# Layer A start-up: deeper weight prefetch through borrowed SBUF, x loads placed in the weight stream, and a re-timed build of h

A Trainium2 kernel in Tile, reviewed for correctness before it was run.

## The reference

~~~python
import math, functools
import jax, jax.numpy as jnp
from jax import lax
import numpy as np
D_MODEL = 1024
BATCH = 1
SEQ = 128
DEPTH = 2
DEC_BATCH = 1
DEC_SEQ = 512
PAST_LEN = 128
GRID_W = 64
N_MIXERS = 2
N_A_LAYERS = (DEPTH + 1) // 2
N_B_LAYERS = DEPTH // 2
EXPAND = 2
E_WIDTH = EXPAND * D_MODEL
CHUNK_A = 128
G_A = 8
H_B = 8
D_K = 128
D_V = E_WIDTH // H_B
KW = H_B * D_K
VW = H_B * D_V
CONV_K = 5
CHUNK_B = 64
B_IN_WIDTH = 2 * KW + 2 * VW + 4 * H_B
DEEPNORM_ALPHA = (2.0 * DEPTH) ** 0.25
DEEPNORM_BETA = (8.0 * DEPTH) ** -0.25
LN_EPS = 1e-6
POS_BASE = 10000.0
kernel_name = "hybrid_gmlp_deltanet_diffusion_step"
def layer_norm(x, g, b):
    xf = x.astype(jnp.float32)
    mu = jnp.mean(xf, axis=-1, keepdims=True)
    var = jnp.mean(jnp.square(xf - mu), axis=-1, keepdims=True)
    return ((xf - mu) * lax.rsqrt(var + LN_EPS) * g.astype(jnp.float32) + b.astype(jnp.float32)).astype(x.dtype)
def l2norm(x):
    return x * lax.rsqrt(jnp.sum(jnp.square(x), axis=-1, keepdims=True) + LN_EPS)
def sincos_1d(pos, dim):
    omega = 1.0 / (POS_BASE ** (jnp.arange(dim // 2, dtype=jnp.float32) / (dim // 2)))
    ang = pos.astype(jnp.float32)[:, None] * omega[None, :]
    return jnp.concatenate([jnp.sin(ang), jnp.cos(ang)], axis=-1)
def grid_pos_embed(n_tokens):
    rows = n_tokens // GRID_W
    e_row = sincos_1d(jnp.arange(rows), D_MODEL // 2)
    e_col = sincos_1d(jnp.arange(GRID_W), D_MODEL // 2)
    emb = jnp.concatenate([
        jnp.broadcast_to(e_row[:, None, :], (rows, GRID_W, D_MODEL // 2)),
        jnp.broadcast_to(e_col[None, :, :], (rows, GRID_W, D_MODEL // 2))], axis=-1)
    return emb.reshape(rows * GRID_W, D_MODEL)
def adaln(cond, w, b):
    mod = jax.nn.silu(cond) @ w + b
    return jnp.split(mod[:, None, :], 3, axis=-1)
def chunk_mlp_mixer(h, w_in, v_ln_g, v_ln_b, w_s, b_s, w_out):
    B, N, _ = h.shape
    u, v, z = jnp.split(h @ w_in, 3, axis=-1)
    u = jax.nn.gelu(u)
    v = layer_norm(jax.nn.gelu(v), v_ln_g, v_ln_b)
    nc = N // CHUNK_A
    v = v.reshape(B, nc, CHUNK_A, G_A, E_WIDTH // G_A)
    mixed = jnp.einsum('gpq,bcqgd->bcpgd', w_s, v) + b_s.T[None, None, :, :, None]
    mixed = mixed.reshape(B, N, E_WIDTH)
    return (u * mixed * jax.nn.silu(z)) @ w_out
def short_conv(x, w):
    C = x.shape[-1]
    pad = CONV_K // 2
    return lax.conv_general_dilated(
        x, w[:, None, :].astype(x.dtype), window_strides=(1,), padding=[(pad, pad)],
        dimension_numbers=('NWC', 'WIO', 'NWC'), feature_group_count=C)
def gated_delta_chunked(q, k, v, g, beta, s0):
    B, N, H, _ = q.shape
    nc = N // CHUNK_B
    def to_chunks(t):
        t = t.reshape((B, nc, CHUNK_B) + t.shape[2:])
        return jnp.moveaxis(t, 3, 2)
    qc, kc, vc, gc, bc = (to_chunks(t) for t in (q, k, v, g, beta))
    gcum = jnp.cumsum(gc, axis=-1)
    idx = jnp.arange(CHUNK_B)
    tril_strict = idx[:, None] > idx[None, :]
    tril_incl = idx[:, None] >= idx[None, :]
    diff = gcum[..., :, None] - gcum[..., None, :]
    decay = jnp.exp(jnp.where(tril_incl, diff, -jnp.inf))
    kb = kc * bc[..., None]
    A = jnp.where(tril_strict, jnp.einsum('bnhid,bnhjd->bnhij', kb, kc) * decay, 0.0)
    lhs = A + jnp.eye(CHUNK_B, dtype=A.dtype)
    rhs = jnp.concatenate([vc * bc[..., None], kb * jnp.exp(gcum)[..., None]], axis=-1)
    sol = lax.linalg.triangular_solve(lhs, rhs, left_side=True, lower=True)
    u_c, w_c = sol[..., :D_V], sol[..., D_V:]
    qk = jnp.where(tril_incl, jnp.einsum('bnhid,bnhjd->bnhij', qc, kc) * decay, 0.0)
    q_dec = qc * jnp.exp(gcum)[..., None]
    k_dec = kc * jnp.exp(gcum[..., -1:] - gcum)[..., None]
    g_last = jnp.exp(gcum[..., -1])
    def step(S, xs):
        qk_i, qd_i, kd_i, u_i, w_i, gl_i = xs
        v_new = u_i - jnp.einsum('bhcd,bhde->bhce', w_i, S)
        o = jnp.einsum('bhcd,bhde->bhce', qd_i, S) + jnp.einsum('bhij,bhje->bhie', qk_i, v_new)
        S = S * gl_i[..., None, None] + jnp.einsum('bhcd,bhce->bhde', kd_i, v_new)
        return S, o
    xs = tuple(jnp.moveaxis(t, 1, 0) for t in (qk, q_dec, k_dec, u_c, w_c, g_last))
    s_fin, o = lax.scan(step, s0, xs)
    o = jnp.moveaxis(jnp.moveaxis(o, 0, 1), 3, 2).reshape(B, N, H, D_V)
    return o, s_fin
def delta_mixer(h, s0_f, s0_b, w_in, conv_w, A_log, dt_bias, norm_g, w_out):
    B, N, _ = h.shape
    proj = h @ w_in
    qkv, z, ab = jnp.split(proj, [2 * KW + VW, 2 * KW + 2 * VW], axis=-1)
    qkv = jax.nn.silu(short_conv(qkv, conv_w)).astype(jnp.float32)
    q, k, v = jnp.split(qkv, [KW, 2 * KW], axis=-1)
    q = l2norm(q.reshape(B, N, H_B, D_K)) * (D_K ** -0.5)
    k = l2norm(k.reshape(B, N, H_B, D_K))
    v = v.reshape(B, N, H_B, D_V)
    ab = ab.astype(jnp.float32).reshape(B, N, 2, 2, H_B)
    g = -jnp.exp(A_log.astype(jnp.float32)) * jax.nn.softplus(ab[:, :, 0] + dt_bias.astype(jnp.float32))
    beta = jax.nn.sigmoid(ab[:, :, 1])
    o_f, s_f = gated_delta_chunked(q, k, v, g[:, :, 0], beta[:, :, 0], s0_f.astype(jnp.float32))
    flip = lambda t: jnp.flip(t, axis=1)
    o_b, s_b = gated_delta_chunked(flip(q), flip(k), flip(v), flip(g[:, :, 1]), flip(beta[:, :, 1]),
                                   s0_b.astype(jnp.float32))
    o = o_f + flip(o_b)
    o = o * lax.rsqrt(jnp.mean(jnp.square(o), axis=-1, keepdims=True) + LN_EPS) * norm_g.astype(jnp.float32)
    y = o.reshape(B, N, VW).astype(h.dtype) * jax.nn.silu(z)
    return y @ w_out, s_f.astype(h.dtype), s_b.astype(h.dtype)
def run_trunk(x, cond, init_states, w_ada, b_ada, ln_g, ln_b,
              a_w_in, a_ln_g, a_ln_b, a_w_s, a_b_s, a_w_out,
              b_w_in, b_conv_w, b_A_log, b_dt_bias, b_norm_g, b_w_out):
    finals = []
    for i in range(DEPTH):
        shift, scale, gate = adaln(cond, w_ada[i], b_ada[i])
        h = x * (1.0 + scale) + shift
        j = i // N_MIXERS
        if i % N_MIXERS == 0:
            y = chunk_mlp_mixer(h, a_w_in[j], a_ln_g[j], a_ln_b[j], a_w_s[j], a_b_s[j], a_w_out[j])
        else:
            y, s_f, s_b = delta_mixer(h, init_states[:, j, 0], init_states[:, j, 1], b_w_in[j], b_conv_w[j],
                                      b_A_log[j], b_dt_bias[j], b_norm_g[j], b_w_out[j])
            finals.append(jnp.stack([s_f, s_b], axis=1))
        x = layer_norm(DEEPNORM_ALPHA * x + gate * y, ln_g[i], ln_b[i])
    return x, jnp.stack(finals, axis=1)
def setup_inputs(seed: int = 0) -> dict:
    key = jax.random.key(seed)
    ks = jax.random.split(key, 24)
    nrm = lambda k, shape, s: jax.random.normal(k, shape, jnp.float32) * s
    dt = jnp.exp(jax.random.uniform(ks[20], (N_B_LAYERS, 2, H_B), jnp.float32,
                                    math.log(1e-3), math.log(1e-1)))
    return {
        "x_prompt": nrm(ks[0], (BATCH, SEQ, D_MODEL), 1.0),
        "x_sample": nrm(ks[1], (DEC_BATCH, DEC_SEQ, D_MODEL), 1.0),
        "state_delta": nrm(ks[2], (DEC_BATCH, N_B_LAYERS, 2, H_B, D_K, D_V), 0.1),
        "c": nrm(ks[3], (DEC_BATCH, D_MODEL), 1.0),
        "c_ctx": nrm(ks[4], (D_MODEL,), 1.0),
        "w_ada": nrm(ks[5], (DEPTH, D_MODEL, 3 * D_MODEL), D_MODEL ** -0.5),
        "b_ada": nrm(ks[6], (DEPTH, 3 * D_MODEL), 0.02),
        "ln_g": 1.0 + nrm(ks[7], (DEPTH, D_MODEL), 0.02),
        "ln_b": nrm(ks[8], (DEPTH, D_MODEL), 0.02),
        "a_w_in": nrm(ks[9], (N_A_LAYERS, D_MODEL, 3 * E_WIDTH), D_MODEL ** -0.5),
        "a_ln_g": 1.0 + nrm(ks[10], (N_A_LAYERS, E_WIDTH), 0.02),
        "a_ln_b": nrm(ks[11], (N_A_LAYERS, E_WIDTH), 0.02),
        "a_w_s": nrm(ks[12], (N_A_LAYERS, G_A, CHUNK_A, CHUNK_A), CHUNK_A ** -0.5),
        "a_b_s": 1.0 + nrm(ks[13], (N_A_LAYERS, G_A, CHUNK_A), 0.02),
        "a_w_out": nrm(ks[14], (N_A_LAYERS, E_WIDTH, D_MODEL), DEEPNORM_BETA * E_WIDTH ** -0.5),
        "b_w_in": nrm(ks[15], (N_B_LAYERS, D_MODEL, B_IN_WIDTH), D_MODEL ** -0.5),
        "b_conv_w": nrm(ks[16], (N_B_LAYERS, CONV_K, 2 * KW + VW), CONV_K ** -0.5),
        "b_A_log": jnp.log(jax.random.uniform(ks[17], (N_B_LAYERS, 2, H_B), jnp.float32, 1.0, 16.0)),
        "b_dt_bias": dt + jnp.log(-jnp.expm1(-dt)),
        "b_norm_g": 1.0 + nrm(ks[18], (N_B_LAYERS, D_V), 0.02),
        "b_w_out": nrm(ks[19], (N_B_LAYERS, VW, D_MODEL), DEEPNORM_BETA * VW ** -0.5),
    }
def reference(x_prompt, x_sample, state_delta, c, c_ctx, w_ada, b_ada, ln_g, ln_b,
              a_w_in, a_ln_g, a_ln_b, a_w_s, a_b_s, a_w_out,
              b_w_in, b_conv_w, b_A_log, b_dt_bias, b_norm_g, b_w_out):
    trunk = functools.partial(run_trunk, w_ada=w_ada, b_ada=b_ada, ln_g=ln_g, ln_b=ln_b,
                              a_w_in=a_w_in, a_ln_g=a_ln_g, a_ln_b=a_ln_b, a_w_s=a_w_s, a_b_s=a_b_s,
                              a_w_out=a_w_out, b_w_in=b_w_in, b_conv_w=b_conv_w, b_A_log=b_A_log,
                              b_dt_bias=b_dt_bias, b_norm_g=b_norm_g, b_w_out=b_w_out)
    zero_states = jnp.zeros((x_prompt.shape[0], N_B_LAYERS, 2, H_B, D_K, D_V), x_prompt.dtype)
    y_prompt, new_state_delta = trunk(x_prompt, c_ctx[None, :], zero_states)
    x_lat = x_sample + grid_pos_embed(x_sample.shape[1]).astype(x_sample.dtype)[None]
    y_sample, _ = trunk(x_lat, c, state_delta)
    return (y_prompt, y_sample, new_state_delta)
_first_inputs = setup_inputs
def setup_inputs(seed=0):
    import zlib
    import numpy as np
    out = dict(_first_inputs(seed))
    spreads = {}
    factors = {'state_delta': 4.034, 'a_ln_g': 8.0, 'a_ln_b': 8.0, 'a_b_s': 8.0, 'b_norm_g': 8.0}
    for name, (base, spread) in spreads.items():
        noise = np.random.default_rng([zlib.crc32(name.encode()), seed]).standard_normal(out[name].shape)
        drawn = base * np.exp(spread * noise) if base else spread * noise
        out[name] = __import__('jax').numpy.asarray(drawn.astype(out[name].dtype))
    for name, factor in factors.items():
        out[name] = (out[name] * factor).astype(out[name].dtype)
    return out
_narrow_inputs = setup_inputs
def setup_inputs(seed=0):
    out = dict(_narrow_inputs(seed))
    wider = {'a_ln_g': 3.7, 'a_ln_b': 3.45, 'a_b_s': 3.52, 'b_norm_g': 4.04}
    for name, times in wider.items():
        mean = out[name].mean()
        out[name] = (mean + times * (out[name] - mean)).astype(out[name].dtype)
    return out
_drawn_inputs = setup_inputs
def setup_inputs(seed=0):
    import zlib
    import numpy as np
    out = dict(_drawn_inputs(seed))
    spreads = {}
    factors = {}
    for name, (base, spread) in spreads.items():
        noise = np.random.default_rng([zlib.crc32(name.encode()), seed]).standard_normal(out[name].shape)
        drawn = base * np.exp(spread * noise) if base else spread * noise
        out[name] = __import__('jax').numpy.asarray(drawn.astype(out[name].dtype))
    for name, factor in factors.items():
        out[name] = (out[name] * factor).astype(out[name].dtype)
    return out
~~~

## The kernel before

This version passed the check below.

Parts that the change does not touch are left out, as marked.

~~~python
import contextlib
import concourse.bass as bass
import concourse.tile as tile
from concourse import mybir
F32 = mybir.dt.float32
F32R = mybir.dt.float32r
F16 = mybir.dt.float16
AF = mybir.ActivationFunctionType
ALU = mybir.AluOpType
PSUM = bass.MemoryType.PSUM
P = 128
D = 1024
E = 2048
KC = D // P
EC = E // P
NPR = 128
NSA = 512
NT = NPR + NSA
TT = NT // P
HALF = NT // 2
H = 8
DV = 256
CONV = 5
PADN = NT + 2
LN_EPS = 1e-6
ALPHA = (2.0 * 2) ** 0.25
GA = 0.7978845608028654
GB = 0.044715
LV = 7
COUNT = {"pp": 2, "pt": 3, "px": 1, "ps": 2}
WHERE = ("pp", "pp", "pt", "pt", "pt"), ("px", "ps", "ps", "pp", "pp", "pt")
RAWS = 3
HIS = 2
RESW = 3
OSB, OYB = 2, 8
NORMSPLIT = 640
MANUAL = {mybir.EngineType.PE, mybir.EngineType.SP}
OB = 8
AB, A16B, TUB, YB, NB, GB_ = (1, 1), (1, 2), (1, 2), (1, 2), (1, 1), (2, 4)
GROUPS = (0,), (1, 4), (2, 3)
KVB = 4
SCAN = (0.0, 1.0)
STEPS = ((0, 0), (0, 1)), ((1, 0), (4, 1)), ((2, 0), (3, 1)), ((3, 0), (2, 1)), ((4, 0), (1, 1))
RB, SB = 4, 4
NORM_LEN = 1.0
CONV_AT, CONV_LEN, POST_AT, POST_LEN, NORM_AT, GATE_AT, GATE_STEP = 1.0, 1.0, 2.0, 1.0, 0.4, 1.5, 0.6
CAT, CLEN = 0.0, 0.9
CSTEP = CLEN / 40 * 4
EARLY = 2
TAIL, LEFT = 6, 768
TAILA, LOA = 6, (0, 1)
VLO = 0, 1, 2
FLAG = 2
NFIRST, AHEAD0, XAHEAD, GSQ = 9, 10, 4, 3
HAT = 0, 2
VACT = 0, 2
GATES = (-1.9, -1.75)
GE = (-1.75, -1.3), (-1.3, -0.6)
GRB = 6
KLEN = 1.5
CFIRST = 0, .9
GWHO = 0, 2, 0, 1
NSPLIT = 4
SPLIT_AT = (1, 2)
def f32(ap):
    return ap.bitcast(F32)
def tok(c):
    s = 0 if c == 0 else 2 + c * P
    return slice(s, s + P)
ZW, ZPOS = (1, 2, 3, 4, 5, 6, 6, 6), 0
START = 2, 0.3, 1
PIECES = {"scan": 24, "chunk": 40, "norm_o": 4, "gate_z": 4, "conv": 8, "post_k": 13,
          "post_q": 7, "post_v": 5, "gates": 7, "gates_e": 26, "residual": 16}
def stages():
    n = 6
    parts = []
    for w in range(-2, H + 1):
        at = lambda d: 0 <= w + d < H
        add = lambda f, arg, t0, t1, k=None: parts.append((f, arg, k or PIECES[f], w + t0, w + t1))
        slots = [("head", w + 2, q) for q in range(4) if at(2)]
        slots[ZPOS:ZPOS] = [("z", h, q) for h in range(H) if ZW[h] == w for q in (4, 5)]
        start = START[w + 2] if w + 2 < len(START) else 0
        wide = (n - start) / len(slots) if slots else 0
        for i, (kind, h, q) in enumerate(slots):
            i = start + i * wide
# ... lines 86 to 95 left out
        if 0 <= w - RESW < 4:
            add("residual", (w - RESW,), 0, 1)
        if at(0):
            add("scan", (w,), *SCAN)
        if at(1):
            for i, cs in enumerate(GROUPS):
                c0, c1 = CFIRST if w < 0 else (CAT, CAT + CLEN)
                step = (c1 - c0) / CLEN * CSTEP
                add("chunk", (w + 1, cs), c0 + i * step, c1 + i * step)
        if at(-1):
            add("norm_o", (w - 1,), NORM_AT / n, (NORM_AT + NORM_LEN) / n)
            for j in range(2):
                add("gate_z", (w - 1, 4 + j), (GATE_AT + GATE_STEP * j) / n, (GATE_AT + 0.5 + GATE_STEP * j) / n)
    return parts
def turns(parts):
    return sorted((f + (k + 0.5) / n * (t - f), i) for i, (_, _, n, f, t) in enumerate(parts)
                  for k in range(n))
class Stream:
    def __init__(self, k, pool, raws, his, lo_engines):
        self.k, self.pool, self.raws, self.his = k, pool, raws, his
        self.lo_engines = lo_engines
        self.items, self.raw, self.parts, self.size, self.at = [], [], [], [], 0
        self.first, self.ahead, self.late = [], raws, {}
        self.split_ahead = his
        self.lo_at = {}
    def add(self, ap, split=True):
        self.items.append((ap, split))
    def load_to(self, last):
        k, nc = self.k, self.k.nc
        while len(self.raw) < min(last, len(self.items)):
            ap, split = self.items[len(self.raw)]
            size = 1
            for d in ap.shape[1:]:
                size *= d
            if len(self.raw) < len(self.first):
                w = self.first[len(self.raw)]
            else:
                w = k.t(self.pool, [P, D], F32, "wraw", bufs=self.raws)
            dst = w[:, 0:size]
            if len(ap.shape) == 3:
                dst = dst.rearrange("p (a b) -> p a b", a=ap.shape[1])
            nc.sync.dma_start(dst, ap)
            self.raw.append(w)
            self.size.append(size)
            self.parts.append(None)
    def split_to(self, last):
        for i in range(max(0, self.at - 1), min(last, len(self.raw))):
            if self.items[i][1] and self.parts[i] is None:
                for _ in self.pieces(i, 1):
                    pass
    def pieces(self, i, n):
        if i >= len(self.raw) or not self.items[i][1] or self.parts[i] is not None:
            return
        k = self.k
        if i in self.late:
            hl = self.late[i]()
        else:
            hl = [k.t(self.pool, [P, D], F32R, x, bufs=self.his) for x in ("whi", "wlo")]
        self.parts[i] = hl
        eng = self.lo_at.get(i) or self.lo_engines[i % len(self.lo_engines)]
        m = self.size[i] // n
        for j in range(n):
            sl = slice(j * m, (j + 1) * m)
            k.split(hl[0][:, sl], hl[1][:, sl], self.raw[i][:, sl], eng)
            yield
    def take(self, n=1, lazy=False):
        self.load_to(self.at + self.ahead)
        self.split_to(self.at + (n if lazy else self.split_ahead))
        out = [self.parts[i] or self.raw[i] for i in range(self.at, self.at + n)]
        self.at += n
        return out[0] if n == 1 else out
class Places:
    def __init__(self, **kw):
        self.__dict__.update(kw)
class Trunk:
    def __init__(self, tc, a, o):
        self.tc, self.nc, self.a, self.o = tc, tc.nc, a, o
        self.n = 0
    def name(self, s):
        self.n += 1
        return f"{s}_{self.n}"
    def t(self, pool, shape, dt, tag, bufs=None):
        kw = {} if bufs is None else {"bufs": bufs}
        return pool.tile(shape, dt, tag=tag, name=self.name(tag), **kw)
    def pool(self, name, bufs=1, **kw):
        return self.tc.tile_pool(name=name, bufs=bufs, reuse_waits="tile", **kw)
    def dram(self, shape, name):
        return self.tc.dram_tile(shape, F32, name=self.name(name))
    def split(self, hi, lo, src, e_lo=None):
        self.nc.scalar.copy(hi, src)
        (e_lo or self.nc.vector).tensor_tensor(lo, src, f32(hi), op=ALU.subtract)
    def mm3(self, out, l_hi, l_lo, r_hi, r_lo, start, stop):
        mm = self.nc.tensor.matmul
# ... lines 189 to 195 left out
        ve = self.t(sp, [P, n], F32, f"ve{n}")
        nc.vector.tensor_scalar(ve, var, eps, None, op0=ALU.add)
        r = self.t(sp, [P, n], F32, f"rs{n}")
        nc.gpsimd.tensor_tensor(r, ve, self.mhalf[:, 0:n], op=ALU.pow)
        return r
    def gelu2(self, sp, dst, u, n):
        nc = self.nc
        sq = self.t(sp, [P, 512], F32, "gsq", bufs=GSQ)[:, 0:n]
        nc.scalar.activation(sq, u, AF.Square)
        nc.gpsimd.tensor_scalar(sq, sq, GB, 1.0, op0=ALU.mult, op1=ALU.add)
        nc.vector.tensor_tensor(sq, u, sq, op=ALU.mult)
        nc.scalar.activation(sq, sq, AF.Tanh, scale=GA)
        nc.vector.scalar_tensor_tensor(dst, sq, 1.0, u, op0=ALU.add, op1=ALU.mult)
    def constants(self, cp, keep):
        nc, a, t = self.nc, self.a, self.t
        load = nc.sync.dma_start
        self.cT = t(cp, [P, KC, 2], F32, "cT")
        load(self.cT, a["cT"])
        self.ws.load_to(2)
        self.sel2 = t(cp, [P, 2], F32, "sel2")
        load(self.sel2, a["sel2"])
        b_adaT = t(cp, [P, 2, KC, 2], F32, "badaT")
        load(b_adaT, a["b_adaT"])
        self.posr = self.spare[:, 0:32].rearrange("p (a b) -> p a b", a=4)
        load(self.posr, a["posr"])
        self.posc = self.spare[:, 32:288].rearrange("p (a b) -> p a b", a=4)
        load(self.posc, a["posc"])
        self.sil = t(cp, [P, KC, 32], F32, "sil")
        nc.vector.memset(self.sil, 0.0)
        th = t(cp, [P, KC, 2], F32, "silth")
        nc.scalar.activation(th, self.cT, AF.Tanh, scale=0.5)
        nc.vector.tensor_scalar(th, th, 0.5, 0.5, op0=ALU.mult, op1=ALU.add)
        nc.vector.tensor_tensor(self.sil[:, :, 0:2], th, self.cT, op=ALU.mult)
        self.b_ada1 = t(cp, [P, 2, KC, 2], F32, "bada1")
        nc.vector.tensor_copy(self.b_ada1[:, :, :, 0], b_adaT[:, :, :, 0])
        nc.vector.tensor_scalar(self.b_ada1[:, :, :, 1], b_adaT[:, :, :, 1], 1.0, None, op0=ALU.add)
        self.mhalf = t(keep, [P, 8], F32, "mhalf")
        nc.vector.memset(self.mhalf, -0.5)
        self.st = t(keep, [P, 2, KC, 2, 2], F32, "st")
    def late_constants(self, cp):
        nc, a, t = self.nc, self.a, self.t
        self.ident = t(cp, [P, P], F32, "ident")
        nc.sync.dma_start(self.ident, a["ident"])
        self.gate_d = [self.dram([2, D], "gate") for _ in range(2)]
        self.n1 = [self.dram([P, D], "n1") for _ in range(TT)]
        self.x1 = [self.dram([P, D], "x1") for _ in range(TT)]
    def mod_block(self, sp, pp):
        nc, t = self.nc, self.t
        ps = t(pp, [P, 512], F32, "pmod")
        wa = self.ws.take(2)
        for i in range(2):
            w = wa[i].rearrange("p (k n) -> p k n", k=4)
# ... lines 248 to 252 left out
        return m
    def mod_shift_scale(self, sp, pp, layer, kc):
        nc = self.nc
        m = self.mod_block(sp, pp)
        yield
        pt = self.t(pp, [P, 512], F32, "pmod")
        for s in range(2):
            nc.tensor.matmul(pt[:, 2 * s : 2 * s + 2], m[:, s * P : (s + 1) * P], self.sel2, start=True, stop=True)
        for s in range(2):
            nc.vector.tensor_scalar(self.st[:, layer, kc, s, :], pt[:, 2 * s : 2 * s + 2],
                                    self.b_ada1[:, layer, kc, s : s + 1], None, op0=ALU.add)
    def mod_gate(self, sp, pp, layer, blk):
        nc, t = self.nc, self.t
        m = self.mod_block(sp, pp)
        yield
        pg = t(pp, [P, 512], F32, "pmod")
        nc.tensor.matmul(pg[0:2, 0:256], self.sel2, m, start=True, stop=True)
        g = t(sp, [2, 256], F32, "grow")
        cols = slice(blk * 256, (blk + 1) * 256)
        b = t(sp, [2, 256], F32, "gb")
        nc.sync.dma_start(b, self.a["b_adag"][layer : layer + 1, cols].broadcast_to([2, 256]))
        nc.vector.tensor_tensor(g, pg[0:2, 0:256], b, op=ALU.add)
        nc.sync.dma_start(self.gate_d[layer][:, cols], g)
    def make_h(self, sp, pp, kc):
        nc, t = self.nc, self.t
        while len(self.xs) < min(KC, kc + XAHEAD):
            self.xs.append(self.xall[:, len(self.xs) * NT : (len(self.xs) + 1) * NT])
            nc.sync.dma_start(self.xs[-1], self.a["xT"][len(self.xs) - 1])
        x = self.xs[kc]
        yield from self.mod_shift_scale(sp, pp, 0, kc)
        st = self.st[:, 0, kc]
        xs = x[:, NPR:NT].rearrange("p (r c) -> p r c", r=8)
        if kc < 4:
            pos = self.posr[:, kc, :, None].broadcast_to([P, 8, 64])
        else:
            pos = self.posc[:, kc - 4, None, :].broadcast_to([P, 8, 64])
        nc.vector.tensor_tensor(xs, xs, pos, op=ALU.add)
        for c, sl in ((0, slice(0, NPR)), (1, slice(NPR, NT))):
            nc.vector.tensor_scalar(x[:, sl], x[:, sl], st[:, 1, c : c + 1], st[:, 0, c : c + 1],
                                    op0=ALU.mult, op1=ALU.add)
        self.split(self.hT_hi[:, kc, :], self.hT_lo[:, kc, :], x)
    def layer_a(self, py):
        tc, nc, a, t, pool = self.tc, self.nc, self.a, self.t, self.pool
        with pool("a_v") as pv, pool("a_c") as pc:
            early = t(pv, [P, TT, E], F32, "vh").rearrange("p a b -> p (a b)")
            self.xall = early[:, 0 : KC * NT]
            self.ws.first += [early[:, KC * NT + i * D : KC * NT + (i + 1) * D] for i in range(5)]
            wsT = t(pc, [P, 8, P], F32, "wsT")
            bmap = t(pc, [P, EC, P], F32, "bmap")
            glnT = t(pc, [P, EC], F32, "glnT")
            stats = t(pc, [P, TT, 4, 6], F32, "stats")
            with (pool("a_pv", 6, space=PSUM) as ppv, pool("a_pm", 2, space=PSUM) as ppm,
                  pool("a_r") as pr_, pool("a_sv", 3) as ps_):
                lbT = t(pr_, [P, EC], F32, "lbT")
                bs = t(pr_, [P, 8, P], F32, "bs")
                ones = t(pr_, [P, P], F32, "ones")
                self.xs = []
                for blk in range(4):
                    pt = [t(ppv, [P, 512], F32, "pacc") for _ in range(TT)]
                    for kc in range(KC):
                        if (blk, kc) == (0, 0):
                            for _ in self.make_h(ps_, ppm, 0):
                                pass
                        if kc % 2 == 0:
                            w_hi, w_lo = (w.rearrange("p (k n) -> p k n", k=2) for w in self.ws.take())
                        coming = self.make_h(ps_, ppm, kc + 1) if blk == 0 and kc + 1 < KC else iter(())
                        for i in range(TT):
                            if i in HAT:
                                next(coming, None)
                            sl = slice(i * P, (i + 1) * P)
                            self.mm3(pt[i], self.hT_hi[:, kc, sl], self.hT_lo[:, kc, sl],
                                     w_hi[:, kc % 2, :], w_lo[:, kc % 2, :], kc == 0, kc == KC - 1)
                    if blk == 0:
                        vh = t(pv, [P, TT, E], F32, "vh")
                        self.ws.ahead = self.ws.raws
                        nc.sync.dma_start(wsT, a["wsT"])
                        nc.sync.dma_start(glnT, a["a_gT"])
                        nc.sync.dma_start(lbT, a["a_bT"])
                        nc.sync.dma_start(bs, a["a_bs"].rearrange("o (g n) -> o g n", g=8).broadcast_to([P, 8, P]))
                        nc.vector.tensor_scalar(lbT, lbT, 0.25, None, op0=ALU.mult)
                        nc.vector.tensor_scalar(bs, bs, 0.25, None, op0=ALU.mult)
                        nc.vector.memset(ones, 1.0)
                        nc.vector.tensor_scalar(glnT, glnT, 0.25, None, op0=ALU.mult)
                        self.late_constants(self.cp)
                    for i in range(TT):
                        dst = vh[:, i, blk * 512 : (blk + 1) * 512]
                        self.gelu2(ps_, dst, pt[i], 512)
                        nc.vector.bn_stats(stats[:, i, blk, :], dst)
                    if blk == 3:
                        for i in range(TT):
                            mv = t(ps_, [P, 2], F32, "mv")
                            nc.vector.bn_aggr(mv, stats[:, i])
                            r = self.rstd(ps_, mv[:, 1:2], 4.0 * LN_EPS)
                            if i in VACT:
                                nc.scalar.activation(vh[:, i, :], vh[:, i, :], AF.Identity, scale=r,
                                                     bias=self.shift(ps_, mv[:, 0:1], r))
                            else:
                                nc.vector.tensor_scalar(vh[:, i, :], vh[:, i, :], mv[:, 0:1], r,
                                                        op0=ALU.subtract, op1=ALU.mult)
                    if blk == 1:
                        for n in range(2):
                            pr = t(ppm, [P, 512], F32, "pmod")
                            nc.tensor.matmul(pr, ones, wsT[:, 4 * n : 4 * n + 4, :], start=True, stop=True)
                            rs = pr.rearrange("p (g n) -> p g n", g=4)
                            for j in range(8):
                                c = 8 * n + j
                                nc.vector.scalar_tensor_tensor(bmap[:, c, :], rs[:, j // 2, :], lbT[:, c : c + 1],
                                                               bs[:, c // 2, :], op0=ALU.mult, op1=ALU.add)
                y = t(py, [P, EC, NT], F32, "y")
                adas = [(0, KC + b) for b in range(4)] + [(1, b) for b in range(KC + 4)]
                acc = lambda: t(ppv, [P, 512], F32, "pacc")
                for c in range(EC):
                    pu = []
                    for s in range(2):
                        w_hi, w_lo = (w.rearrange("p (k n) -> p k n", k=KC) for w in self.ws.take())
                        for n in range(2):
                            p = acc()
                            for kc in range(KC):
                                sl = slice(n * HALF, (n + 1) * HALF)
                                self.mm3(p[:, 0:HALF], w_hi[:, kc, :], w_lo[:, kc, :],
                                         self.hT_hi[:, kc, sl], self.hT_lo[:, kc, sl], kc == 0, kc == KC - 1)
                            pu.append(p[:, 0:HALF])
                    layer, blk = adas[c]
                    mod = (self.mod_shift_scale(ps_, ppm, layer, blk) if blk < KC
                           else self.mod_gate(ps_, ppm, layer, blk - KC))
                    next(mod)
                    g2 = t(ps_, [P, NT], F32, "xT")
                    th = t(ps_, [P, NT], F32, "thz", bufs=2)
                    for n in range(2):
                        sl = slice(n * HALF, (n + 1) * HALF)
                        self.gelu2(ps_, g2[:, sl], pu[n], HALF)
                        z = pu[2 + n]
                        nc.scalar.activation(th[:, sl], z, AF.Tanh, scale=0.5)
                        nc.vector.scalar_tensor_tensor(th[:, sl], th[:, sl], 1.0, z, op0=ALU.add, op1=ALU.mult)
                    nc.gpsimd.tensor_tensor(g2, g2, th, op=ALU.mult)
                    mx = t(ps_, [P, NT], F32, "mx", bufs=1)
                    for i0, n in ((0, 3), (3, 2)):
                        px = acc()
# ... lines 391 to 397 left out
                    nc.vector.tensor_tensor(y[:, c, :], mx, g2, op=ALU.mult)
                    next(mod, None)
        return y
    def out_phase(self, layer, o):
# ... lines 402 to 405 left out
        for hf in range(2):
            for c in range(2):
                nc.sync.dma_start(gates[hf][:, c, :], self.gate_d[layer][c : c + 1, hf * 512 : (hf + 1) * 512]
                                  .broadcast_to([P, 512]))
        early = []
        for hf in range(2):
            if layer:
                self.ws.lo_engines = [nc.vector]
            pt = [[(slice(512 // n * j, 512 // n * (j + 1)), o.acc(hf, i + j)) for j in range(n)]
                  for i in range(TT) for n in (1 + hf * (i == TT - 1),)]
            def mms(i, kc, ys, w, part):
                sl = slice(i * P, (i + 1) * P)
                for cols, p in part:
                    self.mm3(p[:, 0 : cols.stop - cols.start], ys[0][:, sl], ys[1][:, sl],
                             w[0][:, kc % 2, cols], w[1][:, kc % 2, cols], kc == 0, kc == EC - 1)
            def done(i, cols, p):
                n = cols.stop - cols.start
                at = hf * 512 + cols.start
                res = rt[i][:, at : at + n]
                tmp = t(o.ps, [P, 512], F32, "otmp", bufs=2)[:, 0:n]
                nc.vector.tensor_tensor(tmp, p[:, 0:n], gates[hf][:, min(i, 1), cols], op=ALU.mult)
                eng = nc.vector if hf else nc.gpsimd
                eng.tensor_tensor(res, res, tmp, op=ALU.add)
                if hf:
                    count(i, at, n)
            def count(i, at, n):
                for k in range(at, at + n, 256):
                    nc.vector.bn_stats(stats[:, i, k // 256, :], rt[i][:, k : k + 256])
            tail = 0 if hf == 0 else o.tail
            for kc in range(EC - tail):
                if kc % 2 == 0:
                    w = [x.rearrange("p (k n) -> p k n", k=2) for x in self.ws.take()]
                if hf == 1 and kc == EC - tail - 2 and tail > 4:
                    self.ws.ahead, self.ws.split_ahead = tail // 2 + 1, tail // 2
                ys = early.pop(0) if early else o.get(hf, kc)
                for i in range(TT):
                    mms(i, kc, ys, w, pt[i])
                if hf == 1 and 2 <= kc < 2 + TT:
                    count(kc - 2, 0, 512)
                if hf == 0 and kc < TT:
                    self.load_residual(o, layer, kc, rt[kc])
            if tail:
                w2 = [[x[:, 0:D].rearrange("p (k n) -> p k n", k=2) for x in self.ws.take()] for _ in range(tail // 2)]
                yy = [o.get(hf, kc) for kc in range(EC - tail, EC)]
            if hf == 0:
                self.ws.load_to(self.ws.at + self.ws.ahead)
                self.ws.split_to(self.ws.at + self.ws.split_ahead)
                early = [o.get(1, kc) for kc in range(EARLY)]
            ends = []
            for i in range(TT):
# ... lines 456 to 459 left out
                if hf == 1:
                    mv = t(o.ps, [P, 2], F32, "omv", bufs=2)
                    nc.vector.bn_aggr(mv, stats[:, i])
                    r = self.rstd(o.ps, mv[:, 1:2], LN_EPS)
                    ends.append(o.finish(i, rt[i], mv[:, 0:1], r))
                    next(ends[i], None)
                    if i >= o.lag:
                        next(ends[i - o.lag], None)
            for end in ends:
                next(end, None)
    def shift(self, sp, mean, r):
        nm = self.t(sp, [P, 1], F32, "onm", bufs=2)
# ... lines 472 to 489 left out
    def out_a(self, y):
        nc, a, t = self.nc, self.a, self.t
        lnT = t(self.ca, [P, 2, KC], F32, "lnT")
        nc.sync.dma_start(lnT, a["lnT"])
        gs = t(self.ca, [P, KC, 2], F32, "gs")
        bs = t(self.ca, [P, KC, 2], F32, "bs")
        st = self.st[:, 1]
        nc.vector.tensor_tensor(gs, st[:, :, 1, :], lnT[:, 0, :, None].broadcast_to([P, KC, 2]), op=ALU.mult)
        nc.vector.tensor_tensor(bs, st[:, :, 1, :], lnT[:, 1, :, None].broadcast_to([P, KC, 2]), op=ALU.mult)
        nc.vector.tensor_tensor(bs, bs, st[:, :, 0, :], op=ALU.add)
        with (self.pool("o_pa", 6, space=PSUM) as ppa, self.pool("o_pt", 2, space=PSUM) as pp,
# ... lines 501 to 817 left out
    def chunk(self, h, cs):
# ... lines 819 to 823 left out
        W = 2 * nt * P
# ... lines 825 to 841 left out
        A = t(b1, [P, 2, nt, P], F32, f"A{nt}", bufs=AB[nt - 1])
# ... lines 843 to 846 left out
        M = t(b1, [P, nt, 4, P], F32, f"M{nt}")
# ... lines 848 to 901 left out
        U = U16[:, 0:W].rearrange("p (s t n) -> p s t n", s=2, t=nt)
# ... lines 903 to 914 left out
        T = t(b1, [P, 2, nt, P], F16, f"T16{nt}", bufs=NB[nt - 1])
# ... lines 916 to 933 left out
        G = t(b1, [P, nt, 4, P], F32, f"G{nt}", bufs=GB_[nt - 1])
# ... lines 935 to 943 left out
    def scan(self, h):
# ... lines 945 to 952 left out
        def state(d):
            s = t(b1, [P, DV], F32, "S", bufs=SB)
            nc.sync.dma_start(s, a["state"][d, h])
            return s
        def load(c):
            v = t(b1, [P, DV], F32, "v", bufs=KVB)
            nc.sync.dma_start(v, self.kv_d[h][:, c, P : P + DV])
            return v
        seen = [0] * TT
        def unit(c, d, v):
            S = nxt[d] if c else None
            G = ch[c]
# ... lines 965 to 1012 left out
        for step in STEPS:
            units = []
            for c, d in step:
                kv = load(c) if c else prompt or load(c)
                if c == 0:
                    prompt = kv
                units.append(unit(c, d, kv))
            yield from together(*units)
    def norm_o(self, h):
        nc, t = self.nc, self.t
# ... lines 1023 to 1037 left out
    def project_z(self, h, q):
        nc = self.nc
        if h == H - 2:
            z2 = self.t(self.b1, [P, NT + 6], F32, f"xp{q - 4}")[:, 0:NT]
        else:
            z2 = self.t(self.b1, [P, NT], F32, "z2", bufs=2)
        self.zz[h, q] = z2
        def evac(n, ps):
            dst = z2[:, n * HALF : (n + 1) * HALF]
            nc.scalar.activation(dst, ps[:, 0:HALF], AF.Tanh, scale=0.5)
            nc.vector.scalar_tensor_tensor(dst, dst, 1.0, ps[:, 0:HALF], op0=ALU.add, op1=ALU.mult)
        yield from self.project(evac)
    def gate_z(self, h, q):
        nc, t = self.nc, self.t
        z2, o = self.zz[h, q], self.oo[h]
        j = q - 4
        for c0 in (1, 0):
            p = self.flip(lambda c: o[c][:, j * P : (j + 1) * P], c0)
            yield
            sl = slice(c0 * P, (c0 + p.shape[1]) * P)
            nc.vector.scalar_tensor_tensor(z2[:, sl], p.rearrange("p c n -> p (c n)"), self.ngT[:, j : j + 1],
                                           z2[:, sl], op0=ALU.mult, op1=ALU.mult)
        nc.sync.dma_start(self.y_d[2 * h + j], z2)
        yield
    def out_b(self):
        nc, a, t = self.nc, self.a, self.t
        with self.pool("ob_c") as pc:
            o = Places(pc=pc, ps=pc, tail=TAIL, lag=0)
            o.gate = [(pool, [P, 2, 512], F32, x) for pool, x in ((pc, "gate0"), (self.b1, "M2"))]
            high = lambda: t(self.b1, [P, 2 * NT], F32R, "kq", bufs=3)
            low = lambda n: t(self.b1, [P, n], F32R, "G2", bufs=GB_[1])
            place = lambda: [high(), low(D)]
            for i in range(1, TAIL // 2 - 1):
                self.ws.late[len(self.ws.items) - i] = place
            ln1 = self.ln_rows(pc, 1, "ln1")
            pair, resident = [None], []
            def acc(hf, i):
                return self.bank(WHERE[hf][i], [P, 512])
            def get(hf, kc):
                if kc >= KC and hf == 1:
                    return [x[:, kc - KC, :] for x in resident]
                if kc == KC:
                    resident[:] = [t(self.ph, [P, KC, NT], F32R, x) for x in ("hThi", "hTlo")]
                if kc < KC and kc % 2 == 0:
                    pair[:] = [high()]
                if kc < KC:
                    hi, lo = pair[0][:, kc % 2 * NT : (kc % 2 + 1) * NT], low(NT)
                else:
                    hi, lo = (x[:, kc - KC, :] for x in resident)
                y = t(self.b2, [P, PADN], F32, "cacc")[:, 0:NT]
                nc.sync.dma_start(y, self.y_d[kc])
                self.split(hi, lo, y)
                return hi, lo
            def finish(i, n, mean, r):
                dst = self.o["y_prompt"] if i == 0 else self.o["y_sample"][(i - 1) * P : i * P, :]
                left, right = slice(0, LEFT), slice(LEFT, D)
                x = n[:, left]
                nc.vector.scalar_tensor_tensor(x, x, mean, ln1[:, 0, left], op0=ALU.subtract, op1=ALU.mult)
                nc.vector.scalar_tensor_tensor(x, x, r, ln1[:, 1, left], op0=ALU.mult, op1=ALU.add)
                nc.sync.dma_start(dst[:, left], x)
                nm = self.shift(pc, mean, r)
                x = n[:, right]
                nc.scalar.activation(x, x, AF.Identity, scale=r, bias=nm)
                nc.gpsimd.tensor_tensor(x, x, ln1[:, 0, right], op=ALU.mult)
                nc.gpsimd.tensor_tensor(x, x, ln1[:, 1, right], op=ALU.add)
# ... lines 1103 to 1106 left out
    def stream(self):
        s, a = self.ws, self.a
        def ada(layer, blk):
            for i in range(2):
                s.add(a["w_ada"][layer, blk, i], split=False)
        for kc in range(KC):
            ada(0, kc)
            if kc % 2 == 0:
                s.add(a["w_v"][0, :, kc : kc + 2, :])
        for blk in range(1, 4):
            for kc in range(0, KC, 2):
                s.add(a["w_v"][blk, :, kc : kc + 2, :])
        adas = [(0, KC + b) for b in range(4)] + [(1, b) for b in range(KC + 4)]
        for c in range(EC):
# ... lines 1121 to 1123 left out
        for hf in range(2):
            for kc in range(0, EC, 2):
                s.add(a["a_wo"][hf, :, kc : kc + 2, :])
        for f, arg, *_ in sorted(stages(), key=lambda p: p[3] + 0.5 / p[2] * (p[4] - p[3])):
            if f.startswith("project_"):
                s.add(a["w_b"][arg])
            elif f == "gates":
                s.add(a["w_ab"])
        for hf in range(2):
            for kc in range(0, EC, 2):
                s.add(a["b_wo"][hf, :, kc : kc + 2, :])
    def run(self):
        nc, t, pool = self.nc, self.t, self.pool
        with pool("const") as self.cp, pool("w") as pw, pool("hT") as self.ph:
            self.hT_hi = t(self.ph, [P, KC, NT], F32R, "hThi")
            self.hT_lo = t(self.ph, [P, KC, NT], F32R, "hTlo")
            with pool("a_y") as py, pool("a_k") as self.ca:
                self.ws = Stream(self, pw, RAWS, HIS, [nc.vector, nc.vector, nc.gpsimd])
                self.stream()
                first = t(py, [P, EC, NT], F32, "y").rearrange("p a b -> p (a b)")
                self.ws.first = [first[:, i * D : (i + 1) * D] for i in range(NFIRST)]
                self.ws.ahead = AHEAD0
                self.spare = first[:, NFIRST * D : (NFIRST + 1) * D]
                self.constants(self.ca, self.cp)
                y = self.layer_a(py)
                self.out_a(y)
            self.layer_b()
def trunk(tc, a, o):
    Trunk(tc, a, o).run()
def sincos(pos, dim):
    import numpy as np
    n = np.float32
    omega = n(1.0) / (n(10000.0) ** (np.arange(dim // 2, dtype=n) / n(dim // 2)))
    ang = pos.astype(n)[:, None] * omega.astype(n)[None, :]
    return np.concatenate([np.sin(ang), np.cos(ang)], axis=-1).astype(n)
def layout(i):
    import numpy as np
    c_ = np.ascontiguousarray
    a = {}
    x = np.concatenate([i["x_prompt"][0], i["x_sample"][0]], axis=0)
    a["x"] = c_(x)
    a["xT"] = c_(x.T.reshape(KC, P, NT))
    er, ec = sincos(np.arange(8), 512), sincos(np.arange(64), 512)
    a["posr"] = c_(er.T.reshape(4, P, 8).transpose(1, 0, 2))
    a["posc"] = c_(ec.T.reshape(4, P, 64).transpose(1, 0, 2))
    a["pos"] = c_(np.concatenate([np.repeat(er, 64, axis=0), np.tile(ec, (8, 1))], axis=1))
    cc = np.stack([i["c_ctx"], i["c"][0]], axis=0)
    a["cT"] = c_(cc.T.reshape(KC, P, 2).transpose(1, 0, 2))
    r = np.arange(P)
    a["sel2"] = c_((r[:, None] % 32 == np.arange(2)[None, :]).astype(np.float32))
# ... lines 1174 to 1206 left out
    a["masks"] = c_(np.stack([p > f, p < f, p <= f, p >= f], axis=1).astype(np.float32))
    odd = lambda x, b: x // b % 2
    join = lambda b, m, n: ((m == n) * 1 - ((m // (2 * b) == n // (2 * b)) & (odd(m, b) != odd(n, b)))).astype(np.float16)
    m = join(1, p, f)
    a["wm0"] = c_(np.stack([np.where(p >= f, m, 0), np.where(p <= f, m, 0)], axis=1).astype(np.float16))
    wm = []
    for l in range(1, LV):
        cols = np.argsort(odd(r, 1 << l), kind="stable")
        m = join(1 << l, p, f)[:, cols].reshape(P, 2, 1, 64)
        wm.append(np.concatenate([m, m], axis=2))
    a["wm"] = c_(np.stack(wm, axis=1))
    return a
_OUTS = [("y_prompt", (NPR, D)), ("y_sample", (NSA, D)), ("new_state", (2, H, P, DV))]
def kernel(**inputs):
    import numpy as np
    import concourse.bacc as bacc
    from concourse.bass_utils import run_bass_kernel_spmd
    nc = bacc.Bacc("TRN2", target_bir_lowering=False, num_devices=1)
    arrays, a, o = {}, {}, {}
    for name, v in layout({k: np.asarray(v) for k, v in inputs.items()}).items():
        arrays[f"in_{name}"] = v
        a[name] = nc.dram_tensor(f"in_{name}", v.shape, mybir.dt.from_np(v.dtype), kind="ExternalInput").ap()
    for name, shape in _OUTS:
        o[name] = nc.dram_tensor(f"out_{name}", shape, F32, kind="ExternalOutput").ap()
    with tile.TileContext(nc) as tc:
        trunk(tc, a, o)
    r = run_bass_kernel_spmd(nc, [arrays], core_ids=[0]).results[0]
    return (r["out_y_prompt"].reshape(1, NPR, D), r["out_y_sample"].reshape(1, NSA, D),
            r["out_new_state"].reshape(1, 1, 2, H, P, DV))
~~~

## The change

The change aims to keep DMA and TensorE busy during the first block of layer A. Weight items are prefetched up to fourteen ahead into the still-unused `y` and `vh` tiles, and the nine `y` slices are used again for the rest of the `w_v` weights. Each x slice is loaded just behind its adaLN weights. The `w_v` items of block 0 are split at chosen points, and `h` is built a step earlier, with ScalarE writing the high part straight from x. Small constants move to the ScalarE DMA queue.

~~~diff
--- before.py
+++ after.py
@@ -50,10 +50,9 @@
 TAIL, LEFT = 6, 768
 TAILA, LOA = 6, (0, 1)
 VLO = 0, 1, 2
 FLAG = 2
-NFIRST, AHEAD0, XAHEAD, GSQ = 9, 10, 4, 3
-HAT = 0, 2
+NFIRST, NEARLY, GSQ = 9, 5, 3
 VACT = 0, 2
 GATES = (-1.9, -1.75)
 GE = (-1.75, -1.3), (-1.3, -0.6)
 GRB = 6
@@ -117,14 +116,18 @@
         self.items, self.raw, self.parts, self.size, self.at = [], [], [], [], 0
         self.first, self.ahead, self.late = [], raws, {}
         self.split_ahead = his
         self.lo_at = {}
+        self.before, self.own = {}, set()
     def add(self, ap, split=True):
         self.items.append((ap, split))
     def load_to(self, last):
         k, nc = self.k, self.k.nc
-        while len(self.raw) < min(last, len(self.items)):
+        last = min(last, len(self.items), max(len(self.first), self.at + self.raws))
+        while len(self.raw) < last:
             ap, split = self.items[len(self.raw)]
+            if len(self.raw) in self.before:
+                self.before[len(self.raw)]()
             size = 1
             for d in ap.shape[1:]:
                 size *= d
             if len(self.raw) < len(self.first):
@@ -139,9 +142,9 @@
             self.size.append(size)
             self.parts.append(None)
     def split_to(self, last):
         for i in range(max(0, self.at - 1), min(last, len(self.raw))):
-            if self.items[i][1] and self.parts[i] is None:
+            if self.items[i][1] and self.parts[i] is None and i not in self.own:
                 for _ in self.pieces(i, 1):
                     pass
     def pieces(self, i, n):
         if i >= len(self.raw) or not self.items[i][1] or self.parts[i] is not None:
@@ -158,8 +161,10 @@
             sl = slice(j * m, (j + 1) * m)
             k.split(hl[0][:, sl], hl[1][:, sl], self.raw[i][:, sl], eng)
             yield
     def take(self, n=1, lazy=False):
+        while self.at in self.own:
+            self.at += 1
         self.load_to(self.at + self.ahead)
         self.split_to(self.at + (n if lazy else self.split_ahead))
         out = [self.parts[i] or self.raw[i] for i in range(self.at, self.at + n)]
         self.at += n
@@ -207,20 +212,20 @@
         nc.scalar.activation(sq, sq, AF.Tanh, scale=GA)
         nc.vector.scalar_tensor_tensor(dst, sq, 1.0, u, op0=ALU.add, op1=ALU.mult)
     def constants(self, cp, keep):
         nc, a, t = self.nc, self.a, self.t
-        load = nc.sync.dma_start
+        load = nc.scalar.dma_start
         self.cT = t(cp, [P, KC, 2], F32, "cT")
-        load(self.cT, a["cT"])
-        self.ws.load_to(2)
+        nc.sync.dma_start(self.cT, a["cT"])
         self.sel2 = t(cp, [P, 2], F32, "sel2")
         load(self.sel2, a["sel2"])
         b_adaT = t(cp, [P, 2, KC, 2], F32, "badaT")
         load(b_adaT, a["b_adaT"])
         self.posr = self.spare[:, 0:32].rearrange("p (a b) -> p a b", a=4)
         load(self.posr, a["posr"])
+        self.ws.load_to(self.ws.ahead)
         self.posc = self.spare[:, 32:288].rearrange("p (a b) -> p a b", a=4)
-        load(self.posc, a["posc"])
+        nc.sync.dma_start(self.posc, a["posc"])
         self.sil = t(cp, [P, KC, 32], F32, "sil")
         nc.vector.memset(self.sil, 0.0)
         th = t(cp, [P, KC, 2], F32, "silth")
         nc.scalar.activation(th, self.cT, AF.Tanh, scale=0.5)
@@ -272,32 +277,42 @@
         b = t(sp, [2, 256], F32, "gb")
         nc.sync.dma_start(b, self.a["b_adag"][layer : layer + 1, cols].broadcast_to([2, 256]))
         nc.vector.tensor_tensor(g, pg[0:2, 0:256], b, op=ALU.add)
         nc.sync.dma_start(self.gate_d[layer][:, cols], g)
+    def load_x(self, kc):
+        self.nc.sync.dma_start(self.xall[:, kc * NT : (kc + 1) * NT], self.a["xT"][kc])
     def make_h(self, sp, pp, kc):
         nc, t = self.nc, self.t
-        while len(self.xs) < min(KC, kc + XAHEAD):
-            self.xs.append(self.xall[:, len(self.xs) * NT : (len(self.xs) + 1) * NT])
-            nc.sync.dma_start(self.xs[-1], self.a["xT"][len(self.xs) - 1])
-        x = self.xs[kc]
-        yield from self.mod_shift_scale(sp, pp, 0, kc)
-        st = self.st[:, 0, kc]
+        x = self.xall[:, kc * NT : (kc + 1) * NT]
         xs = x[:, NPR:NT].rearrange("p (r c) -> p r c", r=8)
         if kc < 4:
             pos = self.posr[:, kc, :, None].broadcast_to([P, 8, 64])
         else:
             pos = self.posc[:, kc - 4, None, :].broadcast_to([P, 8, 64])
         nc.vector.tensor_tensor(xs, xs, pos, op=ALU.add)
-        for c, sl in ((0, slice(0, NPR)), (1, slice(NPR, NT))):
-            nc.vector.tensor_scalar(x[:, sl], x[:, sl], st[:, 1, c : c + 1], st[:, 0, c : c + 1],
-                                    op0=ALU.mult, op1=ALU.add)
-        self.split(self.hT_hi[:, kc, :], self.hT_lo[:, kc, :], x)
+        yield from self.mod_shift_scale(sp, pp, 0, kc)
+        st = self.st[:, 0, kc]
+        hi, lo = self.hT_hi[:, kc, :], self.hT_lo[:, kc, :]
+        for c, sl in ((1, slice(NPR, NT)), (0, slice(0, NPR))):
+            scale, bias = st[:, 1, c : c + 1], st[:, 0, c : c + 1]
+            nc.scalar.activation(hi[:, sl], x[:, sl], AF.Identity, scale=scale, bias=bias)
+            h = t(sp, [P, NT], F32, "xT")[:, sl]
+            nc.vector.tensor_scalar(h, x[:, sl], scale, bias, op0=ALU.mult, op1=ALU.add)
+            nc.vector.tensor_tensor(lo[:, sl], h, f32(hi[:, sl]), op=ALU.subtract)
     def layer_a(self, py):
         tc, nc, a, t, pool = self.tc, self.nc, self.a, self.t, self.pool
         with pool("a_v") as pv, pool("a_c") as pc:
             early = t(pv, [P, TT, E], F32, "vh").rearrange("p a b -> p (a b)")
             self.xall = early[:, 0 : KC * NT]
-            self.ws.first += [early[:, KC * NT + i * D : KC * NT + (i + 1) * D] for i in range(5)]
+            ws, fresh = self.ws, self.ws.first
+            ws.first = fresh + [early[:, KC * NT + i * D : KC * NT + (i + 1) * D] for i in range(NEARLY)] + 2 * fresh
+            ws.ahead = NFIRST + NEARLY
+            for kc in range(KC):
+                ws.before[2 * kc + 2 + (kc + 1) // 2] = lambda kc=kc: self.load_x(kc)
+            wv = [2, 7, 12, 17]
+            ws.own.update(wv)
+            ws.lo_at.update((i, nc.vector) for i in wv)
+            self.constants(self.ca, self.cp)
             wsT = t(pc, [P, 8, P], F32, "wsT")
             bmap = t(pc, [P, EC, P], F32, "bmap")
             glnT = t(pc, [P, EC], F32, "glnT")
             stats = t(pc, [P, TT, 4, 6], F32, "stats")
@@ -305,27 +320,34 @@
                   pool("a_r") as pr_, pool("a_sv", 3) as ps_):
                 lbT = t(pr_, [P, EC], F32, "lbT")
                 bs = t(pr_, [P, 8, P], F32, "bs")
                 ones = t(pr_, [P, P], F32, "ones")
-                self.xs = []
+                hs = [self.make_h(ps_, ppm, kc) for kc in range(KC)]
+                turn = {(0, 0): 1, (0, 1): 1}
+                for kc in range(2, KC):
+                    turn[kc - 2, TT - 1] = turn[kc - 1, 1] = kc
                 for blk in range(4):
                     pt = [t(ppv, [P, 512], F32, "pacc") for _ in range(TT)]
                     for kc in range(KC):
                         if (blk, kc) == (0, 0):
-                            for _ in self.make_h(ps_, ppm, 0):
-                                pass
+                            next(hs[0])
+                            list(ws.pieces(wv[0], 2))
+                            next(hs[0], None)
                         if kc % 2 == 0:
-                            w_hi, w_lo = (w.rearrange("p (k n) -> p k n", k=2) for w in self.ws.take())
-                        coming = self.make_h(ps_, ppm, kc + 1) if blk == 0 and kc + 1 < KC else iter(())
+                            w = ws.parts[wv[kc // 2]] if blk == 0 else ws.take()
+                            w_hi, w_lo = (x.rearrange("p (k n) -> p k n", k=2) for x in w)
                         for i in range(TT):
-                            if i in HAT:
-                                next(coming, None)
+                            if blk == 0 and i == 2 and kc % 2 and kc < KC - 1:
+                                list(ws.pieces(wv[(kc + 1) // 2], 2))
+                            if blk == 0 and (kc, i) in turn:
+                                next(hs[turn[kc, i]], None)
                             sl = slice(i * P, (i + 1) * P)
                             self.mm3(pt[i], self.hT_hi[:, kc, sl], self.hT_lo[:, kc, sl],
                                      w_hi[:, kc % 2, :], w_lo[:, kc % 2, :], kc == 0, kc == KC - 1)
                     if blk == 0:
                         vh = t(pv, [P, TT, E], F32, "vh")
-                        self.ws.ahead = self.ws.raws
+                        ws.ahead = NFIRST
+                        ws.load_to(ws.at + ws.ahead)
                         nc.sync.dma_start(wsT, a["wsT"])
                         nc.sync.dma_start(glnT, a["a_gT"])
                         nc.sync.dma_start(lbT, a["a_bT"])
                         nc.sync.dma_start(bs, a["a_bs"].rearrange("o (g n) -> o g n", g=8).broadcast_to([P, 8, P]))
@@ -357,8 +379,9 @@
                             for j in range(8):
                                 c = 8 * n + j
                                 nc.vector.scalar_tensor_tensor(bmap[:, c, :], rs[:, j // 2, :], lbT[:, c : c + 1],
                                                                bs[:, c // 2, :], op0=ALU.mult, op1=ALU.add)
+                ws.ahead = ws.raws
                 y = t(py, [P, EC, NT], F32, "y")
                 adas = [(0, KC + b) for b in range(4)] + [(1, b) for b in range(KC + 4)]
                 acc = lambda: t(ppv, [P, 512], F32, "pacc")
                 for c in range(EC):
@@ -1141,11 +1164,9 @@
                 self.ws = Stream(self, pw, RAWS, HIS, [nc.vector, nc.vector, nc.gpsimd])
                 self.stream()
                 first = t(py, [P, EC, NT], F32, "y").rearrange("p a b -> p (a b)")
                 self.ws.first = [first[:, i * D : (i + 1) * D] for i in range(NFIRST)]
-                self.ws.ahead = AHEAD0
                 self.spare = first[:, NFIRST * D : (NFIRST + 1) * D]
-                self.constants(self.ca, self.cp)
                 y = self.layer_a(py)
                 self.out_a(y)
             self.layer_b()
 def trunk(tc, a, o):
~~~

## The check

The check is the build for the chip, then a run in the instruction-level simulator with its race detector on. The run must end, and the outputs must be finite and agree with the reference within bounds. The ways it can end:

A. it passes
B. a data race: two accesses to the same memory (SBUF, PSUM or DRAM) that nothing orders, a PSUM bank conflict among them
C. a semaphore race: a wait that different increments can meet, or an increment or clear that is not ordered with a wait and can change what the wait sees
D. deadlock or hang: instructions wait on each other for ever, whether the build finds the cycle, the simulator stops, or the run times out
E. NaN or inf turns up in an output or on the way
F. wrong values: finite, but they differ from the reference by more than the check allows
G. a read of memory that was never written or still holds another tile's data, or an access out of bounds
H. the build refuses the kernel: no space, an operand or instruction that the hardware rules do not allow, or a check of the builder such as low-precision accumulation
I. the chip stops the program with an error

## The review, before the run

**Stream ring, the riskiest part.** `stream()` gives this order:
- Items 0–19 are the adaLN pairs, with `w_v` block 0 at 2, 7, 12 and 17. This matches `wv = [2, 7, 12, 17]`.
- Items 20–31 are `w_v` blocks 1–3.

`ws.first = fresh + [early...] + 2 * fresh` has 9 + 5 + 18 = 32 entries. Items 0–8 sit in fresh 0–8 and items 9–13 in `early`. Items 14–22 sit in fresh 0–8, and items 23–31 in fresh 0–8 again. Item j in 14–22 therefore replaces item j−14, while item j in 23–31 replaces item j−9.

During block 0 the code holds `ws.ahead = NFIRST + NEARLY`, which is 14. The new cap in `load_to` is `max(len(self.first), self.at + self.raws)`. That is 32 here, so it limits nothing. The adaLN takes in order:

| take | at | loads | replaces |
|---|---|---|---|
| 1 | 0 | none (0–13 came in `constants`) | – |
| 2 | 3 | 14–16 | 0–2, already read |
| 3 | 5 | 17, 18 | 3, 4, already read |
| 4 | 8 | 19–21 | 5–7, already read (`pieces(7)` at kc 1, i 2; this take at i 4) |
| 5 | 10 | 22, 23 | 8 already read; **14 unread** |
| 6 | 13 | 24–26 | **15, 16, 17 unread** |
| 7 | 15 | 27, 28 | **18, 19 unread** |
| 8 | 18 | 29–31 | **20, 21, 22 unread** |

Item 14 is the second half of the adaLN weights for kc 5. Take 6 reads it after item 23 has landed in the same slice. Item 17 is split at kc 5, i 2, but item 26 was issued over it at kc 3, i 4. The adaLN weights of kc 6 and 7 and the first three items of block 1 go the same way. All nine items 14–22 are replaced before use. `ws.ahead = NFIRST` after block 0 comes too late, because all 32 loads have been issued by then.

Tile orders the accesses in code order: write 14, write 23, then the matmul read. No race is reported. The bytes are written, finite and in the same tile, so no unwritten or stale-tile read is reported either. Every item is 1024 columns, so shapes hide the swap. Shift and scale of three of eight channel blocks, the last quarter of block 0's contraction and three quarters of block 1's all use foreign weights. The error is far beyond fp32-split accuracy.

**x loads.** `ws.before` puts x 0–7 ahead of items 2, 5, 7, 10, 12, 15, 17 and 20. x7 is issued at take 4, and `hs[7]` first reads it at kc 5, i 4. Safe.

**Turns.** `turn` finishes `hs[kc]` at (kc−1, 1), before the matmuls of kc. At most one later generator is half done, so two `pmod` banks suffice.

**`take` skipping `own`.** No adaLN pair straddles an owned index. `pieces` always finds its raw item loaded, so `ws.parts[...]` is filled.

**Tile slots.** `early` has its last reader inside block 0, before the new `vh` is written. The tile under `first` has its last reader at item 31, before the new `y`. `whi`/`wlo` with two buffers, and `xT` with three, are released in code order. Items 32 and 33 go to `wraw` within its three slots. SP waits only on earlier work, so there is no cycle.

**Pools and queues.** `constants` now runs with more pools open, as `late_constants(self.cp)` already did. `nc.scalar.dma_start` is a plain load on a hardware queue.

**Numerics of h.** ScalarE's affine is one fused rounding, as the Trainium skill's "ScalarE: Activation LUTs" states. `h` may round differently on VectorE, but `lo = h - hi` absorbs that. Scale and bias are [P, 1] slices, and `hi` stays F32R as before.

The least trusted place is `+ 2 * fresh` together with `ws.ahead = NFIRST + NEARLY`.

Chances: A 3%, B 2%, C 1%, D 3%, E 1%, F 86%, G 2%, H 2%, I 0%.
Forecast: F.

## The result

The version gave wrong values.

~~~text
output 0 (1, 128, 1024): relative error 8.380e-01 (under 2e-2 is asked for); farthest at (0, 46, 939): -2.758779287338257 for 4.154698848724365
output 1 (1, 512, 1024): relative error 8.588e-01 (under 2e-2 is asked for); farthest at (0, 103, 470): -3.106265068054199 for 4.388891696929932
output 2 (1, 1, 2, 8, 128, 256): relative error 9.877e-01 (under 2e-2 is asked for); farthest at (0, 0, 1, 5, 32, 120): 1.0013105869293213 for 3.367479085922241
~~~

## The repair

A later version passed the same check. Against the failing version:

~~~diff
--- before.py
+++ after.py
@@ -111,25 +111,27 @@
                   for k in range(n))
 class Stream:
     def __init__(self, k, pool, raws, his, lo_engines):
         self.k, self.pool, self.raws, self.his = k, pool, raws, his
         self.lo_engines = lo_engines
         self.items, self.raw, self.parts, self.size, self.at = [], [], [], [], 0
         self.first, self.ahead, self.late = [], raws, {}
         self.split_ahead = his
         self.lo_at = {}
-        self.before, self.own = {}, set()
+        self.before, self.own, self.user = {}, set(), {}
     def add(self, ap, split=True):
         self.items.append((ap, split))
     def load_to(self, last):
         k, nc = self.k, self.k.nc
         last = min(last, len(self.items), max(len(self.first), self.at + self.raws))
         while len(self.raw) < last:
+            if self.user.get(len(self.raw), -1) >= self.at:
+                break
             ap, split = self.items[len(self.raw)]
             if len(self.raw) in self.before:
                 self.before[len(self.raw)]()
             size = 1
             for d in ap.shape[1:]:
                 size *= d
             if len(self.raw) < len(self.first):
                 w = self.first[len(self.raw)]
             else:
@@ -299,18 +301,20 @@
             nc.vector.tensor_scalar(h, x[:, sl], scale, bias, op0=ALU.mult, op1=ALU.add)
             nc.vector.tensor_tensor(lo[:, sl], h, f32(hi[:, sl]), op=ALU.subtract)
     def layer_a(self, py):
         tc, nc, a, t, pool = self.tc, self.nc, self.a, self.t, self.pool
         with pool("a_v") as pv, pool("a_c") as pc:
             early = t(pv, [P, TT, E], F32, "vh").rearrange("p a b -> p (a b)")
             self.xall = early[:, 0 : KC * NT]
             ws, fresh = self.ws, self.ws.first
             ws.first = fresh + [early[:, KC * NT + i * D : KC * NT + (i + 1) * D] for i in range(NEARLY)] + 2 * fresh
+            ws.user = {i: i - (NFIRST + NEARLY if i < 2 * NFIRST + NEARLY else NFIRST)
+                       for i in range(NFIRST + NEARLY, len(ws.first))}
             ws.ahead = NFIRST + NEARLY
             for kc in range(KC):
                 ws.before[2 * kc + 2 + (kc + 1) // 2] = lambda kc=kc: self.load_x(kc)
             wv = [2, 7, 12, 17]
             ws.own.update(wv)
             ws.lo_at.update((i, nc.vector) for i in wv)
             self.constants(self.ca, self.cp)
             wsT = t(pc, [P, 8, P], F32, "wsT")
             bmap = t(pc, [P, EC, P], F32, "bmap")
~~~

## Which parts matter

Each of these was run through the same check:

- only the part of the repair at lines 120 to 120 (from `self.before, self.own = {}, set()`) of the failing version: gave wrong values, as before
- only the part of the repair at lines 308 to 308 (from `ws.ahead = NFIRST + NEARLY`) of the failing version: gave wrong values, as before
- the repair without its part at lines 120 to 120 (from `self.before, self.own = {}, set()`) of the failing version: passed the check
- the repair without its part at lines 127 to 127 (from `ap, split = self.items[len(self.raw)]`) of the failing version: gave wrong values, as before
- the repair without its part at lines 308 to 308 (from `ws.ahead = NFIRST + NEARLY`) of the failing version: gave wrong values, as before

## Why

**The fault.** Two lines of `layer_a` do not fit each other: `ws.first = fresh + [...] + 2 * fresh` and `ws.ahead = NFIRST + NEARLY`.

The list has 9 + 5 + 9 + 9 = 32 places. Items 14–22 take the nine `fresh` places again, 14 items after their first users. Items 23–31 take the same nine places only 9 items after items 14–22. A read-ahead of 14 is safe at the first reuse distance and too deep for the second.

Nothing in `load_to` stops it. The cap `max(len(self.first), self.at + self.raws)` is 32 throughout block 0.

**Order of events.** During block 0, `take` first steps `at` over owned items, then calls `load_to(self.at + self.ahead)`.
- At the take with `at` = 10, the limit is 24. Items 22 and 23 are issued, and 23 goes over item 14.
- At `at` = 13, items 24–26 go over 15–17. The same take then hands out item 14, which already holds item 23.
- At `at` = 15, items 27 and 28 go over 18 and 19. Items 15 and 16 are handed out with the contents of 24 and 25.
- At kc 5, i 2, `ws.pieces(wv[(kc + 1) // 2], 2)` splits item 17, which holds 26.
- At `at` = 18, items 29–31 go over 20–22, and 18 and 19 are handed out with 27 and 28.

So the adaLN weights of kc 5 (second half), kc 6 and kc 7 are `w_v` data. Block 0's last `w_v` item and the first three of block 1 are later `w_v` items. Three of eight channel blocks of `hT` are wrong, and the v, u and z projections of layer A all read `hT`. The damage therefore reaches all three outputs, with relative errors 0.838, 0.859 and 0.988.

The checker reported neither a race nor an unwritten read. Each load and read touches one live tile, Tile orders them as the code does, and the bytes are written. They are simply the wrong item's bytes.

**The repair.** Two parts do the work. `ws.user` records, for each of items 14–31, the item that last held its place. The test `if self.user.get(len(self.raw), -1) >= self.at:` with its `break` holds a load until that item has been taken.

With it, item 23 waits for `at` = 15, and items 24–26 wait for `at` = 18. Items 27 and 28 come with the `load_to` after block 0. Items 29–31 follow one at each of the last three takes of block 1.

Owned items are covered only through `at`. This is enough because item 17 is split at kc 5, i 2, before the take at kc 5, i 4 steps over it. Items 2 and 7 are likewise split before their places are loaded again.

The runs agree. Without the test, or without the map, the values stay wrong. The map alone also fails, since nothing reads it.

The change in `__init__` is not needed: the repair without it passes. `layer_a` sets `ws.user` before `self.constants` makes the first `load_to` call. Alone it changes nothing.

This is a cure, because the load now comes after the last read in code order. The rest of the large change is unaltered in the version that passed.

**Not settled.** No run separates the share of the misread adaLN items from that of the misread `w_v` items, and the exact error figures are not derived here. Starting with a read-ahead of 9 would also respect both reuse distances by count, with less prefetch; not run.

## On a chip

A chip would very likely give the same wrong outputs with no error, because the built program itself puts the later load before the read and the semaphores that Tile generates enforce that order. This rests on the code; no run on a chip is shown.

## The review in hindsight

The forecast was right, and so was the cause. The deciding step was to write out the 32 places and note the two distances: "Item j in 14–22 therefore replaces item j−14, while item j in 23–31 replaces item j−9." Setting a constant read-ahead of 14 against 9 then gave the failing loads take by take.

Two further checks supported the letter F. The cap in `load_to` was evaluated and found to be 32, so it "limits nothing". The review also asked what the checker would see: same tile, written bytes, accesses in code order, equal sizes. That closed B, E and G.

Its list of nine replaced items, 14–22, is exactly the set that the repair's map protects for the second reuse. It also cleared x loads, turns, tile slots and numerics, and the repaired version kept all of these and passed. No real flaw is evident in the argument.

## What to carry to other kernels

When a prefetch list lends the same buffers out more than once, work out the reuse distance at every round and compare the smallest with the read-ahead. A depth that suits the first round can be too deep for the next.

Automatic ordering keeps conflicting accesses in code order; it does not know which load a read was meant to see. A load issued too early into a live tile can give finite wrong values and no race report. Tie each load to the item that last used its place, and check separately any item that is consumed outside the normal counter.
